# A change to a kernel

A Trainium2 kernel in raw Bass. Each change is traced through the code before it is run; then its result is given, and at the end why.

## The inputs

From the reference program:

~~~python
D_MODEL = 1024
BATCH = 1
SEQ = 512
DEPTH = 1
DEC_BATCH = 1
DEC_SEQ = 256
PAST_LEN = 128
HEAD_DIM = 64
N_HEADS_A = 8
N_HEADS_B = 8
N_KV_B = 2
WIDTH_A = N_HEADS_A * HEAD_DIM
WIDTH_B = N_HEADS_B * HEAD_DIM
KV_WIDTH_B = N_KV_B * HEAD_DIM
MIX_WIDTH = WIDTH_A + WIDTH_B
DILATED_PATTERNS = ((128, 1), (512, 4), (2048, 16))
GRID_W = 64
ROPE_THETA = 10000.0
Q_BLOCK = 128
LN_EPS = 1e-5
RMS_EPS = 1e-6
NEG_BIG = -1e30
DEEPNORM_ALPHA = (2.0 * DEPTH) ** 0.25
DEEPNORM_BETA = (8.0 * DEPTH) ** -0.25
IN_SIZES = (WIDTH_A, WIDTH_A, WIDTH_A, WIDTH_A, WIDTH_B, KV_WIDTH_B, KV_WIDTH_B, WIDTH_B)
IN_WIDTH = 4 * WIDTH_A + 2 * WIDTH_B + 2 * KV_WIDTH_B
IN_SPLITS = tuple(int(v) for v in np.cumsum(IN_SIZES)[:-1])
kernel_name = "hymba_dilated_gqa_axial_encoder"
_drawn_inputs = setup_inputs
def setup_inputs(seed: int = 0) -> dict:
    key = jax.random.key(seed)
    ks = jax.random.split(key, 8)
    x_prompt = jax.random.normal(ks[0], (BATCH, SEQ, D_MODEL), jnp.float32)
    x_sample = jax.random.normal(ks[1], (DEC_BATCH, DEC_SEQ, D_MODEL), jnp.float32)
    col_scale = np.concatenate([
        np.ones(WIDTH_A), np.ones(WIDTH_A), np.full(WIDTH_A, DEEPNORM_BETA), np.ones(WIDTH_A),
        np.ones(WIDTH_B), np.ones(KV_WIDTH_B), np.full(KV_WIDTH_B, DEEPNORM_BETA), np.ones(WIDTH_B),
    ]).astype(np.float32)
    w_in = jax.random.normal(ks[2], (DEPTH, D_MODEL, IN_WIDTH), jnp.float32) * (D_MODEL ** -0.5)
    w_in = w_in * jnp.asarray(col_scale)[None, None, :]
    w_out = jax.random.normal(ks[3], (DEPTH, MIX_WIDTH, D_MODEL), jnp.float32) * (MIX_WIDTH ** -0.5) * DEEPNORM_BETA
    q_norm = 1.0 + 0.02 * jax.random.normal(ks[4], (DEPTH, HEAD_DIM), jnp.float32)
    k_norm = 1.0 + 0.02 * jax.random.normal(ks[5], (DEPTH, HEAD_DIM), jnp.float32)
    ln_g = 1.0 + 0.02 * jax.random.normal(ks[6], (DEPTH, D_MODEL), jnp.float32)
    ln_b = 0.02 * jax.random.normal(ks[7], (DEPTH, D_MODEL), jnp.float32)
    return {"x_prompt": x_prompt, "x_sample": x_sample, "w_in": w_in, "w_out": w_out,
            "q_norm": q_norm, "k_norm": k_norm, "ln_g": ln_g, "ln_b": ln_b}
def setup_inputs(seed=0):
    import zlib
    import numpy as np
    out = dict(_drawn_inputs(seed))
    spreads = {}
    factors = {'q_norm': 27.684, 'k_norm': 22.899, 'ln_g': 7.48, 'ln_b': 7.843}
    for name, (base, spread) in spreads.items():
        noise = np.random.default_rng([zlib.crc32(name.encode()), seed]).standard_normal(out[name].shape)
        drawn = base * np.exp(spread * noise) if base else spread * noise
        out[name] = __import__('jax').numpy.asarray(drawn.astype(out[name].dtype))
    for name, factor in factors.items():
        out[name] = (out[name] * factor).astype(out[name].dtype)
    return out
~~~

## The kernel

This version passes the check below. Parts that the changes do not touch are left out, as marked.

~~~python
import math
from contextlib import ExitStack
import numpy as np
import concourse.bass as bass
from concourse import mybir
F32 = mybir.dt.float32
F32R = mybir.dt.float32r
ALU = mybir.AluOpType
ACT = mybir.ActivationFunctionType
AX = mybir.AxisListType
P = 128
D_MODEL = 1024
SEQ, DEC_SEQ = 512, 256
HEAD_DIM = 64
N_HEADS_A, N_HEADS_B, N_KV_B = 8, 8, 2
WIDTH_A, WIDTH_B, KV_WIDTH = N_HEADS_A * HEAD_DIM, N_HEADS_B * HEAD_DIM, N_KV_B * HEAD_DIM
DILATED_PATTERNS = ((128, 1), (512, 4), (2048, 16))
GRID_W = 64
ROPE_THETA = 10000.0
LN_EPS, RMS_EPS = 1e-5, 1e-6
ALPHA = 2.0 ** 0.25
SCALE = HEAD_DIM ** -0.5
NEG_BIG = -1e30
QT = SEQ // P
ST = DEC_SEQ // P
TILES = QT + ST
TOK = TILES * P
KT = D_MODEL // P
CW = 256
HPC = CW // HEAD_DIM
IN_WIDTH = 4 * WIDTH_A + 2 * WIDTH_B + 2 * KV_WIDTH
IN_CHUNKS, OUT_CHUNKS = IN_WIDTH // CW, D_MODEL // CW
COL = dict(qa=0, ka=WIDTH_A, va=2 * WIDTH_A, qb=3 * WIDTH_A, kb=3 * WIDTH_A + WIDTH_B,
           vb=3 * WIDTH_A + WIDTH_B + KV_WIDTH)
H_WIDTH = COL["vb"] + KV_WIDTH
CHUNKS = IN_CHUNKS + OUT_CHUNKS
ORDER = [10, 8, 11, 9, 12, 0, 2, 4, 6, 1, 3, 5, 7]
KEYS_B = 10
ALONE = 3
NORM, ROPE, VALUE, GATE = range(4)
KIND = {8: NORM, 9: NORM, 10: NORM, 11: GATE, 12: GATE, 0: ROPE, 1: ROPE, 2: ROPE, 3: ROPE,
        4: VALUE, 5: VALUE, 6: GATE, 7: GATE}
HOME = {10: COL["kb"], 8: COL["qb"], 9: COL["qb"] + CW, 11: 4, 12: 6, 0: 0, 1: CW, 2: 2 * CW, 3: 3 * CW,
        4: 4 * CW, 5: 5 * CW, 6: 0, 7: 2}
SLICES = KT // 2
RAW = 2
RING = 6
HEADS = N_HEADS_B + N_HEADS_A
UNITS = QT + 1
NU = HEADS * UNITS
GROUPS = QT // 2 + 1
PRING = 4
CONSTS_AFTER = 3
DVE_LOW_CHUNKS = (0, 1, 2, 3)
LAG = 3
STEPS = NU + LAG + 1
SPLIT_STEPS = (73, 75, 77, 79, 80, 81, 82)
OUT_IN_DRAIN = 4
BESIDE = ((0, 3), (5, 9), (55, 44), (62, 50), (65, 52), (72, 54))
MASK_W = (QT - 1) * P + SEQ
C_IDENT, C_MASK = 0, P
C_COSA = C_MASK + MASK_W
C_SINA = C_COSA + QT * HEAD_DIM
C_COSB = C_SINA + QT * HEAD_DIM
C_SINB = C_COSB + QT * HEAD_DIM
C_W = C_SINB + QT * HEAD_DIM
def shape_constants():
    c = np.zeros((P, C_W), np.float32)
    c[:, C_IDENT:C_IDENT + P] = np.eye(P, dtype=np.float32)
    dist = np.arange(P)[:, None] - np.arange(MASK_W)[None, :] + (QT - 1) * P
    count = sum(((dist % dil == 0) & (abs(dist) <= dil * (window // (2 * dil)))).astype(np.int64)
                for window, dil in DILATED_PATTERNS)
    c[:, C_MASK:C_MASK + MASK_W] = np.where(count > 0, np.log(np.maximum(count, 1)) / SCALE, NEG_BIG)
    def angles(pos, dim):
        inv = 1.0 / (np.float32(ROPE_THETA) ** (np.arange(0, dim, 2, dtype=np.float32) / np.float32(dim)))
        a = pos.astype(np.float32)[:, None] * inv.astype(np.float32)[None, :]
        a = np.concatenate([a, a], -1)
        sign = np.where(np.arange(dim) < dim // 2, -1.0, 1.0)
        return np.cos(a), np.sin(a) * sign
# ... lines 80 to 83 left out
    for at, table in ((C_COSA, cos_a), (C_SINA, sin_a), (C_COSB, cos_b), (C_SINB, sin_b)):
        c[:, at:at + QT * HEAD_DIM] = table.reshape(QT, P, HEAD_DIM).transpose(1, 0, 2).reshape(P, -1)
    return c
def head_columns(j):
    if j < N_HEADS_B:
        kv = j // (N_HEADS_B // N_KV_B)
        return (COL["qb"] + 64 * j, COL["kb"] + 64 * kv, COL["vb"] + 64 * kv,
                (WIDTH_A + 64 * j) // P, kv, False)
    h = j - N_HEADS_B
    return (COL["qa"] + 64 * h, COL["ka"] + 64 * h, COL["va"] + 64 * h, 64 * h // P, N_KV_B + h, True)
def head_rows(j):
    return slice(HEAD_DIM * (j % 2), HEAD_DIM * (j % 2 + 1))
def build(nc, x_prompt, x_sample, w_in, w_out, q_norm, k_norm, ln_g, ln_b, consts, y_prompt, y_sample):
    ctx = ExitStack()
    with ctx:
        def sb(name, shape, dt=F32):
            return ctx.enter_context(nc.sbuf_tensor(name, shape, dt))
        def sem(name):
            return ctx.enter_context(nc.semaphore(name))
        t_hi = sb("t_hi", [P, KT, TOK], F32R)
        t_lo = sb("t_lo", [P, KT, TOK], F32R)
        w_hi = sb("w_hi", [P, RING, 2, CW], F32R)
        w_lo = sb("w_lo", [P, RING, 2, CW], F32R)
# ... lines 107 to 115 left out
        raw = sb("raw", [P, RAW, 2, CW])
# ... lines 117 to 121 left out
        prob = sb("prob", [P, PRING, SEQ])
# ... lines 123 to 125 left out
        den = sb("den", [P, 2, TILES])
        norms = prob[:, 0, 0:2 * HEAD_DIM].rearrange("p (w d) -> p w d", w=2)
        ssq = sb("ssq", [P, 2, TILES, HPC])
        squares = tanh[:].rearrange("p (n c) -> p n c", c=CW)
# ... lines 130 to 136 left out
        stats = cst[:, C_COSB:C_COSB + TILES * OUT_CHUNKS * 6] \
            .rearrange("p (t c s) -> p t c s", c=OUT_CHUNKS, s=6)
        mv = cst[:, C_SINB:C_SINB + TILES * 2].rearrange("p (t s) -> p t s", s=2)
        lnr = cst[:, C_SINB + TILES * 2:C_SINB + TILES * 6].rearrange("p (t s) -> p t s", s=4)
        def table(at, t):
            k = t if t < QT else t - QT
            return cst[:, at + k * HEAD_DIM:at + (k + 1) * HEAD_DIM]
        bank = [ctx.enter_context(nc.psum_tensor(f"bank{i}", [P, 512], F32)) for i in range(8)]
        acc, s_ps, pt_ps, o_ps, t_ps = bank[0:2], bank[2:4], bank[4:6], bank[6], bank[7]
        x_loaded = [sem(f"x_loaded{t}") for t in range(TILES)]
        x_half_loaded, ident_loaded, consts_loaded = sem("x_half_loaded"), sem("ident_loaded"), sem("consts_loaded")
        norms_loaded = sem("norms_loaded")
        raw_loaded = [sem(f"raw_loaded{i}") for i in range(RAW)]
        hi_done = sem("w_hi_done")
        w_lo_pool, w_lo_dve = sem("w_lo_pool"), sem("w_lo_dve")
        tables_ready = sem("tables_ready")
        pool_consts = sem("pool_consts")
        xt_written, xt_hi, xt_lo = sem("xt_written"), sem("xt_hi"), sem("xt_lo")
        acc_ready = sem("acc_ready")
        act_evacuated, dve_evacuated = sem("act_evacuated"), sem("dve_evacuated")
        tanh_done = sem("tanh_done")
        products_ready, rope_added = sem("products_ready"), sem("rope_added")
        squared, summed, rstd_ready, normed = sem("squared"), sem("summed"), sem("rstd_ready"), sem("normed")
        pool_step, dve_step = sem("pool_step"), sem("dve_step")
        t_written, t_hi_done, t_lo_done = sem("t_written"), sem("t_hi_done"), sem("t_lo_done")
        v_split, keys_doubled = sem("v_split"), sem("keys_doubled")
        s_ready, s_masked = sem("s_ready"), sem("s_masked")
        exp_done = sem("exp_done")
        pt_ready, pt_hi_done, pt_lo_done = sem("pt_ready"), sem("pt_hi_done"), sem("pt_lo_done")
        pv_done, low_copied = sem("pv_done"), sem("low_copied")
        den_inverted, scaled, mixed = sem("den_inverted"), sem("scaled"), sem("mixed")
        mix_hi, mix_lo_pool, mix_lo_dve = sem("mix_hi"), sem("mix_lo_pool"), sem("mix_lo_dve")
        slice_used = sem("slice_used")
        xres_loaded = sem("xres_loaded")
        ln_loaded = sem("ln_loaded")
        stats_ready, ln_rstd, ln_normed, ln_scaled, y_ready = (
            sem("stats_ready"), sem("ln_rstd"), sem("ln_normed"), sem("ln_scaled"), sem("y_ready"))
        stored = sem("stored")
        block = ctx.enter_context(nc.Block())
        AHEAD = (IN_CHUNKS + 1) * SLICES + RAW
        def kind_of(c):
            return KIND[ORDER[c]] if c < IN_CHUNKS else None
        parts = [2 * (CW // P) if kind_of(c) == GATE else TILES for c in range(CHUNKS)]
        items = [(c, n) for c in range(CHUNKS) for n in range(parts[c])]
        index = {item: i for i, item in enumerate(items)}
        IN_ITEMS = index[(IN_CHUNKS, 0)]
        evac = []
        n_act = n_dve = n_rot = 0
        for c, n in items:
            n_rot += kind_of(c) in (NORM, ROPE)
            if kind_of(c) in (NORM, VALUE):
                n_act += 1
                evac.append((act_evacuated, n_act))
            elif kind_of(c) == ROPE:
                evac.append((products_ready, n_rot))
            else:
                n_dve += 1
                evac.append((dve_evacuated, n_dve))
        gates = [item for item in items if kind_of(item[0]) == GATE]
        ropes = [item for item in items if kind_of(item[0]) in (NORM, ROPE)]
        norm_chunks = [c for c in range(IN_CHUNKS) if kind_of(c) == NORM]
        beside = [item for item in items if ALONE <= item[0] < IN_CHUNKS]
        def items_before(u):
            for (u0, n0), (u1, n1) in zip(BESIDE, BESIDE[1:]):
                if u <= u1:
                    return n0 + (u - u0) * (n1 - n0) // (u1 - u0)
            return len(beside)
        def items_at(u):
            return beside[items_before(u):items_before(u + 1)]
        first_items = beside[:items_before(0)]
        assert BESIDE[-1][1] == len(beside)
        WIDE = 4
        def accumulator(i):
            return s_ps[i - IN_ITEMS - 2] if IN_ITEMS + 2 <= i < IN_ITEMS + WIDE else acc[i % 2]
        def last_in_bank(i):
            return {IN_ITEMS + WIDE: IN_ITEMS, IN_ITEMS + WIDE + 1: IN_ITEMS + 1}.get(i, i - 2)
        def chunk_end(list_, w_chunk):
            c = ORDER.index(w_chunk)
            return sum(1 for item in list_ if item[0] <= c)
        def copies_through(w_chunk):
            c = ORDER.index(w_chunk)
            return evac[index[(c, parts[c] - 1)]][1]
        def heads_chunk(j, what):
            if j < N_HEADS_B:
                return {"q": 8 + j // HPC, "k": KEYS_B, "v": KEYS_B}[what]
            return {"q": 0, "k": 2, "v": 4}[what] + (j - N_HEADS_B) // HPC
        def late_tiles(c, n):
            return range(n * TILES // parts[c], (n + 1) * TILES // parts[c])
        def slices_at(c, n):
            at = {1: [0], 3: [1], 5: [2, 3]} if parts[c] == TILES else {0: [0], 2: [1], 3: [2, 3]}
            return [(c + 1) * SLICES + s for s in at.get(n, [])]
        def on_dve(g):
            return g % 2 == 1 and (g // SLICES in DVE_LOW_CHUNKS)
        def low_taken(g):
            return (w_lo_dve if on_dve(g) else w_lo_pool), sum(1 for s in range(g + 1) if on_dve(s) == on_dve(g))
        def chunk_source(c):
            if c < IN_CHUNKS:
                w, at, order = w_in, ORDER[c] * CW, list(range(KT))
            else:
                w, at, order = w_out, (c - IN_CHUNKS) * CW, split_order
            return w[:, at:at + CW].rearrange("(k p) n -> p k n", p=P), order
        def x_rows(t):
            return x_prompt[t * P:(t + 1) * P, :] if t < QT else x_sample[(t - QT) * P:(t - QT + 1) * P, :]
        def y_rows(t):
            return y_prompt[t * P:(t + 1) * P, :] if t < QT else y_sample[(t - QT) * P:(t - QT + 1) * P, :]
        own_kv = [j == 0 or head_columns(j)[4] != head_columns(j - 1)[4] for j in range(HEADS)]
        def staging(j):
            return [("q", j)] + ([("k", j)] if own_kv[j] else []) + [("r", j)]
        steps = {u: [] for u in range(STEPS)}
        for j in range(HEADS - 1):
            for n, b in enumerate(staging(j + 1)):
                steps[UNITS * j + (0, 2, 3)[n]].append(b)
        first = staging(0)
        t_count = {}
        for b in first + [b for u in range(STEPS) for b in steps[u]]:
            t_count[b] = len(t_count)
        staged = [t_count[staging(j)[-1]] + 1 for j in range(HEADS)]
        split_order = [*range(N_HEADS_A // 2, KT), *range(N_HEADS_A // 2)]
        split_at = dict(zip(SPLIT_STEPS, split_order))
        def group_of(u):
            j, k = divmod(u, UNITS)
            return GROUPS * j + k // 2
        def groups_at(u):
            v = u - LAG - 1
            return [group_of(v)] if 0 <= v < NU and (v == NU - 1 or group_of(v + 1) != group_of(v)) else []
        def mixed_through(j):
            return GROUPS * (j + 1)
        def transposed_at(u):
            return group_of(u) % 2, u % UNITS % 2
        def norm_heads(c):
            return N_KV_B if ORDER[c] == KEYS_B else HPC
        @block.sync
        def _(sp):
            def load_slice(g):
                if g >= RAW:
                    sp.wait_ge(*low_taken(g - RAW))
                c, s = divmod(g, SLICES)
                source, order = chunk_source(c)
                k = order[2 * s]
                sp.dma_start(raw[:, g % RAW, :, :], source[:, k:k + 2, :]) \
                    .then_inc(raw_loaded[g % RAW], 16)
            sp.dma_start(h[:, 0, 0:D_MODEL // 2], x_rows(0)[:, 0:D_MODEL // 2]).then_inc(x_half_loaded, 16)
            sp.dma_start(h[:, 0, D_MODEL // 2:D_MODEL], x_rows(0)[:, D_MODEL // 2:D_MODEL]).then_inc(x_loaded[0], 16)
            for t in range(1, TILES):
                if t <= RAW:
                    load_slice(t - 1)
                sp.dma_start(h[:, t, 0:D_MODEL], x_rows(t)).then_inc(x_loaded[t], 16)
                if t == CONSTS_AFTER:
                    sp.dma_start(cst[:, P:C_W], consts[:, P:C_W]).then_inc(consts_loaded, 16)
            for g in range(RAW, AHEAD):
                load_slice(g)
            sp.wait_ge(t_written, staged[HEADS - 1])
            sp.wait_ge(v_split, HEADS // 2 + N_KV_B)
            for t in range(TILES):
                sp.dma_start(h[:, t, 0:D_MODEL], x_rows(t)).then_inc(xres_loaded, 16)
            for n, src in enumerate((ln_g, ln_b)):
                for k in range(2):
                    sp.dma_start(h[:, 2 * n + k, 2 * WIDTH_A:3 * WIDTH_A],
                                 src[None, k * 512:(k + 1) * 512].to_broadcast([P, 512])).then_inc(ln_loaded, 16)
            for g in range(AHEAD, CHUNKS * SLICES):
                load_slice(g)
            for t in range(TILES):
                for n in range(2):
                    sp.wait_ge(y_ready, 2 * t + n + 1)
                    cols = slice(n * 512, (n + 1) * 512)
                    sp.dma_start(y_rows(t)[:, cols], h[:, t, cols]).then_inc(stored, 16)
            sp.wait_ge(stored, 2 * 16 * TILES)
        @block.tensor
        def _(pe):
            def transpose_batch(dst, pieces):
                for n, src in enumerate(pieces):
                    ins = nc.tensor.transpose(dst[0:src.shape[-1], n * P:(n + 1) * P], src, ident)
                return ins
            def x_transposes(t):
                for b in range(2):
                    pe.wait_ge(x_half_loaded if t == b == 0 else x_loaded[t], 16)
                    i = 2 * t + b
                    if i >= 2:
                        pe.wait_ge(xt_lo, i - 1)
                    transpose_batch(pt_ps[i % 2], [h[:, t, (4 * b + n) * P:(4 * b + n + 1) * P] for n in range(4)]) \
                        .then_inc(xt_written, 1)
            def accumulate(c, n, m):
# ... lines 319 to 324 left out
                if n == 0 and m % 2 == 0:
                    pe.wait_ge(*low_taken(g))
                if c == IN_CHUNKS and n == 0:
                    if k >= N_HEADS_A // 2:
# ... lines 329 to 346 left out
                elif n == parts[c] - 1 and m % 2 == 1:
                    ins.then_inc(slice_used, 1)
            def project(c, n):
                for m in range(KT):
                    accumulate(c, n, m)
            def wide_tile(m):
                if m == 0:
                    pe.wait_ge(s_masked, NU)
                for n in range(WIDE):
                    accumulate(IN_CHUNKS, n, m)
            def t_batch(b):
                n = t_count[b]
                if n:
                    pe.wait_ge(t_lo_done, n)
                qc, kc, _, _, kv, _ = head_columns(b[1])
                if b[0] == "q":
                    pe.wait_ge(rope_added, chunk_end(ropes, heads_chunk(b[1], "q")))
                    pieces = [h[:, t, qc:qc + HEAD_DIM] for t in range(QT)]
                elif b[0] == "k":
                    pe.wait_ge(keys_doubled, kv + 1)
                    pieces = [k_two[:, t, :] for t in range(QT)]
                else:
                    pieces = [h[:, QT + t, qc:qc + HEAD_DIM] for t in range(ST)]
                    if own_kv[b[1]]:
                        pieces += [k_two[:, QT + t, :] for t in range(ST)]
                transpose_batch(t_ps, pieces).then_inc(t_written, 1)
# ... lines 373 to 392 left out
            def prob_transposes(u):
                pe.wait_ge(scaled, u + 1)
                if u >= 2:
                    pe.wait_ge(pt_lo_done, u - 1)
                transpose_batch(pt_ps[u % 2], [prob[:, u % PRING, n * P:(n + 1) * P] for n in range(4)]) \
                    .then_inc(pt_ready, 1)
# ... lines 399 to 417 left out
                    passes = [(o, v, hi), (o[0:HEAD_DIM], v[:, 0:HEAD_DIM], lo)]
                    last = n == keys - 1
                    for out, lhs, rhs in passes[::-1] if last else passes:
                        ins = nc.tensor.matmul(out, lhs, rhs, start=(n == 0 and rhs is hi), stop=(last and rhs is hi))
                ins.then_inc(pv_done, 1)
            pe.wait_ge(ident_loaded, 16)
            x_transposes(0)
            for t in range(TILES):
                if t + 1 < TILES:
                    x_transposes(t + 1)
                pe.wait_ge(xt_lo, 2 * t + 2)
                project(0, t)
            for c in range(1, ALONE):
                for n in range(parts[c]):
                    project(c, n)
            for b, item in zip(first, first_items):
                t_batch(b)
                project(*item)
            for u in range(STEPS):
                if u < NU:
                    scores(u)
                elif u < NU + OUT_IN_DRAIN:
                    wide_tile(u - NU)
                for b in steps[u]:
                    t_batch(b)
                if LAG <= u < NU + LAG:
                    prob_transposes(u - LAG)
                for g in groups_at(u):
                    values(g)
                for item in items_at(u):
                    project(*item)
            for m in range(OUT_IN_DRAIN, KT):
                wide_tile(m)
            for c in range(IN_CHUNKS, CHUNKS):
                for n in range(WIDE if c == IN_CHUNKS else 0, parts[c]):
                    project(c, n)
        def t_destination(b):
            j = b[1]
            kv = head_columns(j)[4]
            if b[0] == "q":
                return [(0, SEQ, q_st[0:HEAD_DIM, j % 2, 0:SEQ])]
            if b[0] == "k":
                return [(0, SEQ, k_hi[:, kv % 2, 0:SEQ])]
            out = [(0, DEC_SEQ, q_st[0:HEAD_DIM, j % 2, SEQ:TOK])]
            if own_kv[j]:
                out.append((DEC_SEQ, 2 * DEC_SEQ, k_hi[:, kv % 2, SEQ:TOK]))
            return out
        @block.scalar
        def _(act):
            act.dma_start(cst[:, 0:P], consts[:, 0:P]).then_inc(ident_loaded, 16)
            act.dma_start(norms[:, 0, :], q_norm[None, :].to_broadcast([P, HEAD_DIM])).then_inc(norms_loaded, 16)
            act.dma_start(norms[:, 1, :], k_norm[None, :].to_broadcast([P, HEAD_DIM])).then_inc(norms_loaded, 16)
            def weights_high(g):
                act.wait_ge(raw_loaded[g % RAW], 16 * (g // RAW + 1))
                if g >= RING:
                    c, s = divmod(g - RING, SLICES)
                    if s < SLICES - 1:
                        act.wait_ge(slice_used, (SLICES - 1) * c + s + 1)
                    else:
                        act.wait_ge(acc_ready, index[(c, parts[c] - 1)] + 1)
                nc.scalar.activation(w_hi[:, g % RING, :, :], raw[:, g % RAW, :, :], ACT.Copy).then_inc(hi_done, 1)
            def x_high(t):
                for b in range(2):
                    i = 2 * t + b
                    act.wait_ge(xt_written, i + 1)
                    nc.scalar.activation(t_hi[:, 4 * b:4 * b + 4, t * P:(t + 1) * P],
                                         pt_ps[i % 2][:].rearrange("p (n q) -> p n q", n=4), ACT.Copy) \
                        .then_inc(xt_hi, 1)
            def evacuate(c, n):
                i = index[(c, n)]
                kind = kind_of(c)
                if kind == ROPE:
                    return
                act.wait_ge(acc_ready, i + 1)
                if kind == GATE:
                    m = gates.index((c, n))
                    w = SEQ if n % 2 == 0 else DEC_SEQ
                    if m >= 1:
                        act.wait_ge(dve_evacuated, m)
                    if n == 0:
                        act.wait_ge(summed, TILES * sum(1 for d in norm_chunks if d < c))
                    nc.scalar.activation(tanh[:, 0:w], acc[i % 2][:, 0:w], ACT.Tanh, scale=0.5) \
                        .then_inc(tanh_done, 1)
                else:
                    at = HOME[ORDER[c]]
                    nc.scalar.activation(h[:, n, at:at + CW], acc[i % 2][:, 0:CW], ACT.Copy).then_inc(act_evacuated, 1)
            def t_high(b):
                n = t_count[b]
                act.wait_ge(t_written, n + 1)
                if b[0] in ("q", "k"):
                    j = b[1]
                    if j >= 2:
                        act.wait_ge(s_ready, UNITS * (j - 1))
                for a, z, dst in t_destination(b):
                    ins = nc.scalar.activation(dst, t_ps[0:dst.shape[0], a:z], ACT.Copy)
                ins.then_inc(t_hi_done, 1)
            def exps(u):
                j, k = divmod(u, UNITS)
                act.wait_ge(s_masked, u + 1)
                rows = [(k, 0, SEQ)] if k < QT else [(QT + t, t * DEC_SEQ, (t + 1) * DEC_SEQ) for t in range(ST)]
                for t, a, z in rows:
                    s = prob[:, u % PRING, a:z]
                    ins = nc.scalar.activation(s, s, ACT.Exp, scale=-1.0, bias=nmax[:, j % 2, t:t + 1],
                                               accum_out=den[:, j % 2, t:t + 1])
                ins.then_inc(exp_done, 1)
            def prob_high(u):
                act.wait_ge(pt_ready, u + 1)
                if group_of(u) >= 2:
                    act.wait_ge(pv_done, group_of(u) - 1)
                slot, place = transposed_at(u)
                nc.scalar.activation(p_hi[:, slot, place, :], pt_ps[u % 2][:], ACT.Copy).then_inc(pt_hi_done, 1)
            def copy_low(g):
                act.wait_ge(pv_done, g + 1)
                rows = head_rows(g // GROUPS)
                nc.scalar.activation(o_lo[rows, :], o_ps[HEAD_DIM:P, 0:2 * P], ACT.Copy).then_inc(low_copied, 1)
            def split_mixed(n):
                e = split_order[n]
                if n == 0:
                    act.wait_ge(acc_ready, IN_ITEMS)
                j = 2 * e - N_HEADS_A if e >= N_HEADS_A // 2 else 2 * e + N_HEADS_B
                act.wait_ge(mixed, mixed_through(j + 1))
                nc.scalar.activation(t_hi[:, e, :], mix_t[:, e, :], ACT.Copy).then_inc(mix_hi, 1)
            for g in range(2):
                weights_high(g)
            x_high(0)
            for g in range(2, 4):
                weights_high(g)
            for t in range(1, TILES):
                x_high(t)
                for g in slices_at(0, t):
                    weights_high(g)
                evacuate(0, t - 1)
            evacuate(0, TILES - 1)
            for c in range(1, ALONE):
                for n in range(parts[c]):
                    for g in slices_at(c, n):
                        weights_high(g)
                    evacuate(c, n)
            for b, (c, n) in zip(first, first_items):
                t_high(b)
                for g in slices_at(c, n):
                    weights_high(g)
                evacuate(c, n)
            for u in range(STEPS):
                for b in steps[u]:
                    t_high(b)
                if LAG <= u < NU + LAG:
                    prob_high(u - LAG)
                if u < NU:
                    exps(u)
                for g in groups_at(u):
                    copy_low(g)
                for c, n in items_at(u):
                    for g in slices_at(c, n):
                        weights_high(g)
                    evacuate(c, n)
                if u in split_at:
                    split_mixed(split_order.index(split_at[u]))
            split_mixed(KT - 1)
            for g in range((IN_CHUNKS + 1) * SLICES, CHUNKS * SLICES):
                weights_high(g)
            for t in range(TILES):
                act.wait_ge(ln_rstd, t + 1)
                r = h[:, t, 0:D_MODEL]
                nc.scalar.activation(r, r, ACT.Identity, scale=lnr[:, t, 0:1], bias=lnr[:, t, 1:2]) \
                    .then_inc(ln_normed, 1)
        @block.vector
        def _(dve):
            links = [0]
            def after(ins):
                links[0] += 1
                ins.then_inc(dve_step, 1)
                dve.wait_ge(dve_step, links[0])
# ... lines 591 to 600 left out
            def heads_of(ap):
                return ap.rearrange("p (m d) -> p m d", d=HEAD_DIM)
            def x_low(t):
                for b in range(2):
                    i = 2 * t + b
                    dve.wait_ge(xt_hi, i + 1)
                    at = t_hi[:, 4 * b:4 * b + 4, t * P:(t + 1) * P]
                    nc.vector.tensor_tensor(t_lo[:, 4 * b:4 * b + 4, t * P:(t + 1) * P],
                                            pt_ps[i % 2][:].rearrange("p (n q) -> p n q", n=4),
                                            at.bitcast(F32), ALU.subtract).then_inc(xt_lo, 1)
            def rotate(src, cos, sin, heads, block_w, n):
                if n >= 2:
                    dve.wait_ge(rope_added, n - 1)
                nc.vector.tensor_tensor(heads_of(tmp_c[:, n % 2, 0:heads * HEAD_DIM]), heads_of(src),
                                        cos[:, None, :].to_broadcast([P, heads, HEAD_DIM]), ALU.mult)
                ins = swap_halves(tmp_s[:, n % 2, 0:heads * HEAD_DIM], src, sin, heads, block_w)
                ins.then_inc(products_ready, 1)
            def sums(c, t):
                i = norm_chunks.index(c)
                n = i * TILES + t
                dve.wait_ge(squared, n + 1)
                m = norm_heads(c)
                nc.vector.reduce_sum(ssq[:, i % 2, t, 0:m], heads_of(squares[:, n % 2, 0:m * HEAD_DIM]), axis=AX.X) \
                    .then_inc(summed, 1)
            def norm_and_rotate(c, t):
                cos, sin = (cos_k, sin_k) if ORDER[c] == KEYS_B else (cos_b, sin_b)
                m = norm_heads(c)
                i = norm_chunks.index(c)
                dve.wait_ge(rstd_ready, i + 1)
                at = HOME[ORDER[c]]
                src = h[:, t, at:at + m * HEAD_DIM]
                k = t if t < QT else t - QT
                r = rstd[:, i % 2, t * HPC:t * HPC + m]
                after(nc.vector.tensor_tensor(heads_of(src), heads_of(src),
                                              r[:, :, None].to_broadcast([P, m, HEAD_DIM]), ALU.mult))
                rotate(src, cos[:, k, :], sin[:, k, :], m, HEAD_DIM // 2, ropes.index((c, t)))
            def evacuate(c, n):
                i = index[(c, n)]
                if kind_of(c) == GATE:
                    m = gates.index((c, n))
                    cols = slice(0, SEQ) if n % 2 == 0 else slice(SEQ, TOK)
                    w = cols.stop - cols.start
                    dve.wait_ge(tanh_done, m + 1)
                    nc.vector.scalar_tensor_tensor(
                        out=mix_t[:, HOME[ORDER[c]] + n // 2, cols], in0=tanh[:, 0:w], scalar=1.0,
                        in1=acc[i % 2][:, 0:w], op0=ALU.add, op1=ALU.mult).then_inc(dve_evacuated, 1)
                elif kind_of(c) == ROPE:
                    dve.wait_ge(acc_ready, i + 1)
                    rotate(acc[i % 2][:, 0:CW], table(C_COSA, n), table(C_SINA, n), HPC, HEAD_DIM,
                           ropes.index((c, n)))
# ... lines 651 to 667 left out
            def prob_low(u):
                dve.wait_ge(pt_hi_done, u + 1)
                slot, place = transposed_at(u)
                nc.vector.tensor_tensor(p_lo[:, slot, place, :], pt_ps[u % 2][:], p_hi[:, slot, place, :].bitcast(F32),
                                        ALU.subtract).then_inc(pt_lo_done, 1)
            def t_low(b):
                n = t_count[b]
                dve.wait_ge(t_hi_done, n + 1)
                for a, z, dst in t_destination(b):
                    if b[0] == "k" or a:
                        kv = head_columns(b[1])[4]
                        lo = k_lo[:, kv % 2, 0:SEQ] if b[0] == "k" else k_lo[:, kv % 2, SEQ:TOK]
                        ins = nc.vector.tensor_tensor(lo, t_ps[:, a:z], dst.bitcast(F32), ALU.subtract)
                    else:
                        low = q_st[HEAD_DIM:P, b[1] % 2, 0:SEQ] if b[0] == "q" else \
                            q_st[HEAD_DIM:P, b[1] % 2, SEQ:TOK]
                        ins = nc.vector.tensor_tensor(low, t_ps[0:HEAD_DIM, a:z], dst.bitcast(F32), ALU.subtract)
                ins.then_inc(t_lo_done, 1)
            def invert(u):
                j, k = divmod(u, UNITS)
                t = slice(k, k + 1) if k < QT else slice(QT, TILES)
                dve.wait_ge(exp_done, u + 1)
                nc.vector.reciprocal(den[:, j % 2, t], den[:, j % 2, t]).then_inc(den_inverted, 1)
            def mix(g):
                j, k = divmod(g, GROUPS)
                rows = head_rows(j)
                dve.wait_ge(low_copied, g + 1)
                o = o_lo[rows, :]
                after(nc.vector.tensor_tensor(o, o_ps[0:HEAD_DIM, 0:2 * P], o, ALU.add))
                gate = mix_t[rows, head_columns(j)[3], 2 * P * k:2 * P * (k + 1)]
                nc.vector.tensor_tensor(gate, o, gate, ALU.mult).then_inc(mixed, 1)
            def weights_low(g):
                if on_dve(g):
                    dve.wait_ge(hi_done, g + 1)
                    nc.vector.tensor_tensor(w_lo[:, g % RING, :, :], raw[:, g % RAW, :, :],
                                            w_hi[:, g % RING, :, :].bitcast(F32), ALU.subtract).then_inc(w_lo_dve, 1)
            def mixed_low(n):
                e = split_order[n]
                dve.wait_ge(mix_hi, n + 1)
                nc.vector.tensor_tensor(t_lo[:, e, :], mix_t[:, e, :], t_hi[:, e, :].bitcast(F32), ALU.subtract) \
                    .then_inc(mix_lo_dve, 1)
            nc.vector.memset(zero[:], 0.0)
            nc.vector.memset(half[:], -0.5).then_inc(pool_consts, 1)
            x_low(0)
            for g in range(SLICES):
                weights_low(g)
            dve.wait_ge(consts_loaded, 16)
            dve.wait_ge(norms_loaded, 32)
            for w, cos, sin in ((1, cos_k[:], sin_k[:]), (0, cos_b, sin_b)):
                g = norms[:, w, :]
                nc.vector.tensor_tensor(cos, cos_b, g[:, None, :].to_broadcast([P, QT, HEAD_DIM]), ALU.mult)
                q = HEAD_DIM // 4
                for k in range(4):
                    o = k ^ 1
                    nc.vector.tensor_tensor(sin[:, :, k * q:(k + 1) * q], sin_b[:, :, k * q:(k + 1) * q],
                                            g[:, None, o * q:(o + 1) * q].to_broadcast([P, QT, q]), ALU.mult) \
                        .then_inc(tables_ready, 1)
                dve.wait_ge(tables_ready, 4 if w else 8)
            for t in range(1, TILES):
                x_low(t)
                for g in slices_at(0, t):
                    weights_low(g)
                sums(0, t - 1)
            sums(0, TILES - 1)
            def after_projection(c, n):
                for g in slices_at(c, n):
                    weights_low(g)
                if kind_of(c) == NORM:
                    sums(c, n)
                if kind_of(c - 1) == NORM:
                    for t in late_tiles(c, n):
                        norm_and_rotate(c - 1, t)
                evacuate(c, n)
            for c in range(1, ALONE):
                for n in range(parts[c]):
                    after_projection(c, n)
            for b, item in zip(first, first_items):
                t_low(b)
                after_projection(*item)
            for u in range(STEPS):
                if 1 <= u < NU + 1:
                    invert(u - 1)
                if u < NU:
                    mask_max(u)
                for b in steps[u]:
                    t_low(b)
                if LAG <= u < NU + LAG:
                    prob_low(u - LAG)
                for g in groups_at(u):
                    mix(g)
                for item in items_at(u):
                    after_projection(*item)
                if split_at.get(u, KT) < N_HEADS_A // 2:
                    mixed_low(split_order.index(split_at[u]))
            mixed_low(KT - 1)
            def residual(c, t):
                i = index[(IN_CHUNKS + c, t)]
                r = h[:, t, c * CW:(c + 1) * CW]
                dve.wait_ge(acc_ready, i + 1)
                after(nc.vector.scalar_tensor_tensor(out=r, in0=r, scalar=ALPHA, in1=accumulator(i)[:, 0:CW],
                                                     op0=ALU.mult, op1=ALU.add))
                nc.vector.bn_stats(stats[:, t, c, :], r).then_inc(dve_evacuated, 1)
                if c == OUT_CHUNKS - 1:
                    dve.wait_ge(*evac[i])
                    nc.vector.bn_aggr(mv[:, t, :], stats[:, t, :, :]).then_inc(stats_ready, 1)
            def affine(t):
                dve.wait_ge(ln_normed, t + 1)
                r = h[:, t, 0:512]
                after(nc.vector.tensor_tensor(r, r, h[:, 0, 2 * WIDTH_A:3 * WIDTH_A], ALU.mult))
                nc.vector.tensor_tensor(r, r, h[:, 2, 2 * WIDTH_A:3 * WIDTH_A], ALU.add).then_inc(y_ready, 1)
                dve.wait_ge(ln_scaled, t + 1)
                r = h[:, t, 512:D_MODEL]
                nc.vector.tensor_tensor(r, r, h[:, 3, 2 * WIDTH_A:3 * WIDTH_A], ALU.add).then_inc(y_ready, 1)
            dve.wait_ge(xres_loaded, 16 * TILES)
            dve.wait_ge(ln_loaded, 64)
# ... lines 783 to 787 left out
            for t in range(TILES - 2, TILES):
                affine(t)
        @block.gpsimd
        def _(pool):
            links = [0]
            def after(ins):
                links[0] += 1
                ins.then_inc(pool_step, 1)
                pool.wait_ge(pool_step, links[0])
            def inverse_root(out, v, y, power):
                after(nc.gpsimd.tensor_tensor(y, v, power, ALU.pow))
                return newton(out, v, y)
            def newton(out, v, y):
                after(nc.gpsimd.tensor_tensor(out, y, y, ALU.mult))
                after(nc.gpsimd.tensor_tensor(out, out, v, ALU.mult))
                after(nc.gpsimd.tensor_scalar(out, out, -0.5, 1.5, ALU.mult, ALU.add))
                return nc.gpsimd.tensor_tensor(out, out, y, ALU.mult)
            def weights_low(g):
                if on_dve(g):
                    return
                pool.wait_ge(hi_done, g + 1)
                nc.gpsimd.tensor_tensor(w_lo[:, g % RING, :, :], raw[:, g % RAW, :, :],
                                        w_hi[:, g % RING, :, :].bitcast(F32), ALU.subtract).then_inc(w_lo_pool, 1)
            def square(c, t):
                n = norm_chunks.index(c) * TILES + t
                m = norm_heads(c)
                pool.wait_ge(*evac[index[(c, t)]])
                if t == 0:
                    before = sum(1 for g in gates if g[0] < c)
                    if before:
                        pool.wait_ge(dve_evacuated, before)
                if n >= 2:
                    pool.wait_ge(summed, n - 1)
                at = HOME[ORDER[c]]
                src = h[:, t, at:at + m * HEAD_DIM]
                nc.gpsimd.tensor_tensor(squares[:, n % 2, 0:m * HEAD_DIM], src, src, ALU.mult).then_inc(squared, 1)
            def head_views(c, t):
                i, m = norm_chunks.index(c), norm_heads(c)
                flat = slice(t * HPC, t * HPC + m)
                return ssq[:, i % 2, t, 0:m], rstd[:, i % 2, flat], scr[:, flat], half[:, 0:m]
            def head_power(c, t):
                i = norm_chunks.index(c)
                pool.wait_ge(summed, i * TILES + t + 1)
                v, _, y, power = head_views(c, t)
                after(nc.gpsimd.tensor_scalar(v, v, 1.0 / HEAD_DIM, RMS_EPS, ALU.mult, ALU.add))
                after(nc.gpsimd.tensor_tensor(y, v, power, ALU.pow))
            def head_rstd(c):
                i, m = norm_chunks.index(c), norm_heads(c)
                if i >= 2:
                    pool.wait_ge(products_ready, (i - 1) * TILES)
                out, y = (a.rearrange("p (t m) -> p t m", m=HPC)[:, :, 0:m] for a in (rstd[:, i % 2, :], scr[:]))
                newton(out, ssq[:, i % 2, :, 0:m], y).then_inc(rstd_ready, 1)
            def add_rotation(c, t):
                n = ropes.index((c, t))
                m = norm_heads(c)
                pool.wait_ge(products_ready, n + 1)
                if ORDER[c] in (0, 1, 2, 3):
                    pool.wait_ge(xt_written, 2 * TILES)
                at = HOME[ORDER[c]]
                nc.gpsimd.tensor_tensor(h[:, t, at:at + m * HEAD_DIM], tmp_c[:, n % 2, 0:m * HEAD_DIM],
                                        tmp_s[:, n % 2, 0:m * HEAD_DIM], ALU.add).then_inc(rope_added, 1)
# ... lines 849 to 859 left out
            def double_keys(j):
                kc, kv, is_a = head_columns(j)[1], *head_columns(j)[4:6]
                pool.wait_ge(rope_added, chunk_end(ropes, heads_chunk(j, "k")))
                if kv:
                    before = max(i for i in range(j) if own_kv[i])
                    pool.wait_ge(t_written, t_count[("r", before)] + 1)
                out = k_two[:].rearrange("p t (n d) -> p t n d", n=2)
                nc.gpsimd.tensor_scalar(out, h[:, :, None, kc:kc + HEAD_DIM].to_broadcast([P, TILES, 2, HEAD_DIM]),
                                        1.0, 0.0, ALU.mult, ALU.add).then_inc(keys_doubled, 1)
            def scale(u):
                j, k = divmod(u, UNITS)
                pool.wait_ge(den_inverted, u + 1)
                rows = [(k, 0, SEQ)] if k < QT else [(QT + t, t * DEC_SEQ, (t + 1) * DEC_SEQ) for t in range(ST)]
                for t, a, z in rows:
                    s = prob[:, u % PRING, a:z]
                    ins = nc.gpsimd.tensor_scalar(s, s, den[:, j % 2, t:t + 1], 0.5, ALU.mult, ALU.mult)
                ins.then_inc(scaled, 1)
            def mixed_low(n):
                e = split_order[n]
                pool.wait_ge(mix_hi, n + 1)
                nc.gpsimd.tensor_tensor(t_lo[:, e, :], mix_t[:, e, :], t_hi[:, e, :].bitcast(F32), ALU.subtract) \
                    .then_inc(mix_lo_pool, 1)
# ... lines 882 to 884 left out
            for t in range(TILES):
                for g in slices_at(0, t):
                    weights_low(g)
                square(0, t)
# ... lines 889 to 891 left out
            head_rstd(0)
            def beside_projection(c, n):
                for g in slices_at(c, n):
                    weights_low(g)
                if kind_of(c) == NORM:
                    square(c, n)
                    if n:
                        head_power(c, n - 1)
                if kind_of(c - 1) == NORM:
                    for t in late_tiles(c, n):
                        add_rotation(c - 1, t)
                if kind_of(c) == NORM and n == TILES - 1:
                    head_power(c, n)
                    head_rstd(c)
                if kind_of(c) == ROPE:
                    add_rotation(c, n)
            for c in range(1, ALONE):
                for n in range(parts[c]):
                    beside_projection(c, n)
            double_keys(0)
            for item in first_items:
                beside_projection(*item)
            split_values(0)
            for u in range(STEPS):
                j, k = divmod(u, UNITS)
                if 1 <= u < NU + 1:
                    scale(u - 1)
                for item in items_at(u):
                    beside_projection(*item)
                if j + 1 < HEADS and own_kv[j + 1] and k == 0:
                    double_keys(j + 1)
                if 0 < j < HEADS and own_kv[j] and k == 2:
                    split_values(j)
                if split_at.get(u, 0) >= N_HEADS_A // 2:
                    mixed_low(split_order.index(split_at[u]))
            for g in range((IN_CHUNKS + 1) * SLICES, CHUNKS * SLICES):
                weights_low(g)
            def scale_second_half(t):
                pool.wait_ge(ln_normed, t + 1)
                r = h[:, t, 512:D_MODEL]
                nc.gpsimd.tensor_tensor(r, r, h[:, 1, 2 * WIDTH_A:3 * WIDTH_A], ALU.mult).then_inc(ln_scaled, 1)
            pool.wait_ge(ln_loaded, 64)
            for t in range(TILES):
# ... lines 935 to 944 left out
def kernel(**inputs):
# ... lines 946 to 959 left out
    args = [nc.dram_tensor(n, a.shape, F32, kind="ExternalInput").ap() for n, a in arrays.items()]
    args += [nc.dram_tensor(n, (s, D_MODEL), F32, kind="ExternalOutput").ap()
# ... lines 962 to 966 left out
~~~

## The check

Each version is built for the chip and then run in the instruction-level simulator with its race detector on. The run must end, and the outputs must be finite and agree with the reference within bounds. A version can fail by a data race, a semaphore race, a deadlock, NaN or inf, wrong values, a read of memory that it has not written, or a refusal by the build. The simulator fills memory that was never written with NaN and refuses most reads of bytes that still belong to an earlier tile.

## Change 1, to the kernel above

~~~diff
--- before.py
+++ after.py
@@ -50,7 +50,8 @@
 NU = HEADS * UNITS
 GROUPS = QT // 2 + 1
 PRING = 4
-CONSTS_AFTER = 3
+CONSTS_AFTER = 2
+EARLY_LOADS = {1: (0, 1, 2, 3)}
 DVE_LOW_CHUNKS = (0, 1, 2, 3)
 LAG = 3
 STEPS = NU + LAG + 1
@@ -146,7 +147,7 @@
         x_loaded = [sem(f"x_loaded{t}") for t in range(TILES)]
         x_half_loaded, ident_loaded, consts_loaded = sem("x_half_loaded"), sem("ident_loaded"), sem("consts_loaded")
         norms_loaded = sem("norms_loaded")
-        raw_loaded = [sem(f"raw_loaded{i}") for i in range(RAW)]
+        raw_loaded = [sem(f"raw_loaded{i}") for i in range(SLICES)]
         hi_done = sem("w_hi_done")
         w_lo_pool, w_lo_dve = sem("w_lo_pool"), sem("w_lo_dve")
         tables_ready = sem("tables_ready")
@@ -196,6 +197,9 @@
         ropes = [item for item in items if kind_of(item[0]) in (NORM, ROPE)]
         norm_chunks = [c for c in range(IN_CHUNKS) if kind_of(c) == NORM]
         beside = [item for item in items if ALONE <= item[0] < IN_CHUNKS]
+        own_kv = [j == 0 or head_columns(j)[4] != head_columns(j - 1)[4] for j in range(HEADS)]
+        def staging(j):
+            return [("q", j)] + ([("k", j)] if own_kv[j] else []) + [("r", j)]
         def items_before(u):
             for (u0, n0), (u1, n1) in zip(BESIDE, BESIDE[1:]):
                 if u <= u1:
@@ -203,7 +207,8 @@
             return len(beside)
         def items_at(u):
             return beside[items_before(u):items_before(u + 1)]
-        first_items = beside[:items_before(0)]
+        first_items = beside[items_before(0) - len(staging(0)):items_before(0)]
+        alone = [item for item in items if 1 <= item[0] < ALONE] + beside[:items_before(0) - len(staging(0))]
         assert BESIDE[-1][1] == len(beside)
         WIDE = 4
         def accumulator(i):
@@ -225,6 +230,11 @@
         def slices_at(c, n):
             at = {1: [0], 3: [1], 5: [2, 3]} if parts[c] == TILES else {0: [0], 2: [1], 3: [2, 3]}
             return [(c + 1) * SLICES + s for s in at.get(n, [])]
+        def raw_slot(g):
+            at = prob[:, g, :].rearrange("p (k c) -> p k c", k=2) if RAW <= g < SLICES else raw[:, g % RAW, :, :]
+            return at
+        def raw_arrival(g):
+            return (raw_loaded[g], 16) if g < SLICES else (raw_loaded[g % RAW], 16 * (1 + (g - SLICES) // RAW + 1))
         def on_dve(g):
             return g % 2 == 1 and (g // SLICES in DVE_LOW_CHUNKS)
         def low_taken(g):
@@ -239,9 +249,6 @@
             return x_prompt[t * P:(t + 1) * P, :] if t < QT else x_sample[(t - QT) * P:(t - QT + 1) * P, :]
         def y_rows(t):
             return y_prompt[t * P:(t + 1) * P, :] if t < QT else y_sample[(t - QT) * P:(t - QT + 1) * P, :]
-        own_kv = [j == 0 or head_columns(j)[4] != head_columns(j - 1)[4] for j in range(HEADS)]
-        def staging(j):
-            return [("q", j)] + ([("k", j)] if own_kv[j] else []) + [("r", j)]
         steps = {u: [] for u in range(STEPS)}
         for j in range(HEADS - 1):
             for n, b in enumerate(staging(j + 1)):
@@ -268,22 +275,21 @@
         @block.sync
         def _(sp):
             def load_slice(g):
-                if g >= RAW:
-                    sp.wait_ge(*low_taken(g - RAW))
+                if g >= SLICES:
+                    sp.wait_ge(*low_taken(g - RAW if g >= SLICES + RAW else g - SLICES))
                 c, s = divmod(g, SLICES)
                 source, order = chunk_source(c)
                 k = order[2 * s]
-                sp.dma_start(raw[:, g % RAW, :, :], source[:, k:k + 2, :]) \
-                    .then_inc(raw_loaded[g % RAW], 16)
+                sp.dma_start(raw_slot(g), source[:, k:k + 2, :]).then_inc(raw_arrival(g)[0], 16)
             sp.dma_start(h[:, 0, 0:D_MODEL // 2], x_rows(0)[:, 0:D_MODEL // 2]).then_inc(x_half_loaded, 16)
             sp.dma_start(h[:, 0, D_MODEL // 2:D_MODEL], x_rows(0)[:, D_MODEL // 2:D_MODEL]).then_inc(x_loaded[0], 16)
             for t in range(1, TILES):
-                if t <= RAW:
-                    load_slice(t - 1)
+                for g in EARLY_LOADS.get(t, ()):
+                    load_slice(g)
                 sp.dma_start(h[:, t, 0:D_MODEL], x_rows(t)).then_inc(x_loaded[t], 16)
                 if t == CONSTS_AFTER:
                     sp.dma_start(cst[:, P:C_W], consts[:, P:C_W]).then_inc(consts_loaded, 16)
-            for g in range(RAW, AHEAD):
+            for g in range(SLICES, AHEAD):
                 load_slice(g)
             sp.wait_ge(t_written, staged[HEADS - 1])
             sp.wait_ge(v_split, HEADS // 2 + N_KV_B)
@@ -427,9 +433,8 @@
                     x_transposes(t + 1)
                 pe.wait_ge(xt_lo, 2 * t + 2)
                 project(0, t)
-            for c in range(1, ALONE):
-                for n in range(parts[c]):
-                    project(c, n)
+            for item in alone:
+                project(*item)
             for b, item in zip(first, first_items):
                 t_batch(b)
                 project(*item)
@@ -468,14 +473,14 @@
             act.dma_start(norms[:, 0, :], q_norm[None, :].to_broadcast([P, HEAD_DIM])).then_inc(norms_loaded, 16)
             act.dma_start(norms[:, 1, :], k_norm[None, :].to_broadcast([P, HEAD_DIM])).then_inc(norms_loaded, 16)
             def weights_high(g):
-                act.wait_ge(raw_loaded[g % RAW], 16 * (g // RAW + 1))
+                act.wait_ge(*raw_arrival(g))
                 if g >= RING:
                     c, s = divmod(g - RING, SLICES)
                     if s < SLICES - 1:
                         act.wait_ge(slice_used, (SLICES - 1) * c + s + 1)
                     else:
                         act.wait_ge(acc_ready, index[(c, parts[c] - 1)] + 1)
-                nc.scalar.activation(w_hi[:, g % RING, :, :], raw[:, g % RAW, :, :], ACT.Copy).then_inc(hi_done, 1)
+                nc.scalar.activation(w_hi[:, g % RING, :, :], raw_slot(g), ACT.Copy).then_inc(hi_done, 1)
             def x_high(t):
                 for b in range(2):
                     i = 2 * t + b
@@ -548,11 +553,10 @@
                     weights_high(g)
                 evacuate(0, t - 1)
             evacuate(0, TILES - 1)
-            for c in range(1, ALONE):
-                for n in range(parts[c]):
-                    for g in slices_at(c, n):
-                        weights_high(g)
-                    evacuate(c, n)
+            for c, n in alone:
+                for g in slices_at(c, n):
+                    weights_high(g)
+                evacuate(c, n)
             for b, (c, n) in zip(first, first_items):
                 t_high(b)
                 for g in slices_at(c, n):
@@ -699,7 +703,7 @@
             def weights_low(g):
                 if on_dve(g):
                     dve.wait_ge(hi_done, g + 1)
-                    nc.vector.tensor_tensor(w_lo[:, g % RING, :, :], raw[:, g % RAW, :, :],
+                    nc.vector.tensor_tensor(w_lo[:, g % RING, :, :], raw_slot(g),
                                             w_hi[:, g % RING, :, :].bitcast(F32), ALU.subtract).then_inc(w_lo_dve, 1)
             def mixed_low(n):
                 e = split_order[n]
@@ -738,9 +742,8 @@
                     for t in late_tiles(c, n):
                         norm_and_rotate(c - 1, t)
                 evacuate(c, n)
-            for c in range(1, ALONE):
-                for n in range(parts[c]):
-                    after_projection(c, n)
+            for item in alone:
+                after_projection(*item)
             for b, item in zip(first, first_items):
                 t_low(b)
                 after_projection(*item)
@@ -806,7 +809,7 @@
                 if on_dve(g):
                     return
                 pool.wait_ge(hi_done, g + 1)
-                nc.gpsimd.tensor_tensor(w_lo[:, g % RING, :, :], raw[:, g % RAW, :, :],
+                nc.gpsimd.tensor_tensor(w_lo[:, g % RING, :, :], raw_slot(g),
                                         w_hi[:, g % RING, :, :].bitcast(F32), ALU.subtract).then_inc(w_lo_pool, 1)
             def square(c, t):
                 n = norm_chunks.index(c) * TILES + t
@@ -905,9 +908,8 @@
                     head_rstd(c)
                 if kind_of(c) == ROPE:
                     add_rotation(c, n)
-            for c in range(1, ALONE):
-                for n in range(parts[c]):
-                    beside_projection(c, n)
+            for item in alone:
+                beside_projection(*item)
             double_keys(0)
             for item in first_items:
                 beside_projection(*item)
~~~

### Trace

1. The diff, in order.
- Constants: `CONSTS_AFTER` goes from 3 to 2, and `EARLY_LOADS = {1: (0, 1, 2, 3)}` is new.
- `raw_loaded` grows from 2 to 4 semaphores (`SLICES` = 8 // 2 = 4).
- `own_kv` and `staging` move up. `first_items` is redefined and `alone` is new.
- `raw_slot(g)` and `raw_arrival(g)` are new. Slices 2 and 3 go to `prob[:, 2, :]` and `prob[:, 3, :]`.
- SP: `load_slice` gets a new wait, slot and semaphore. Four slices load before `x_rows(1)`.
- PE, ACT, DVE, Pool: the loops over chunks 1 and 2 become loops over `alone`. `weights_high` and both `weights_low` read `raw_slot(g)`, and `weights_high` waits on `raw_arrival(g)`.

2. Constants load. Does an earlier `cst[:, P:C_W]` DMA touch anything live? ACT loads columns 0 to P and SP the rest, so they are disjoint. DVE waits `consts_loaded` 16 before multiplying its tables. `stats`, `mv` and `lnr` alias the cos and sin tables only in the final phase. The load carries no wait of its own, so moving it one x tile earlier orders nothing differently for its consumers.

3. The item lists. `staging(0)` is q, k, r because `own_kv[0]` is true, so its length is 3. `items_before(0)` takes the first pair (0,3),(5,9): 3 + 0 = 3. Thus `first_items = beside[0:3]`, as before, and `alone` is chunks 1 and 2 plus `beside[:0]`, which is empty. All four engines run the same sequence as before. `own_kv` needs only `head_columns`, a module function, and `HEADS`; `staging` precedes its use. The list hunks change no schedule.

4. Shapes of the new slots. `prob` is [P, 4, 512] F32. `prob[:, g, :]` with "p (k c) -> p k c", k=2, gives [P, 2, 256], the shape of `raw[:, g % RAW, :, :]` and of the DMA source `source[:, k:k + 2, :]`. Indices 2 and 3 lie within PRING = 4. It is SBUF in F32, legal for an SP DMA, an ACT Copy, a VectorE subtract and a GpSimd subtract.

5. Semaphore values in `raw_arrival`.
- g=0..3: `raw_loaded[g]`, 16.
- g=4: `raw_loaded[0]`, 16*(1+0+1) = 32. g=5: `raw_loaded[1]`, 32. g=6: index 0, 48.
- Middle, g=30: index 0, 16*(1+13+1) = 240. Increments on index 0 come from g=0 and then 4, 6, ..., 30, which is 1+14 = 15 DMAs, 240.
- Last, g=67: 16*(1+31+1) = 528. Index 1 has g=1 and 5, 7, ..., 67, which is 1+32 = 33 DMAs, 528.
Semaphores 2 and 3 get one DMA each. The counts agree.

6. Can two DMAs on one semaphore be in flight together, which the Trainium skill warns can meet a wait early? g=4 is issued after `low_taken(0)`. That increment follows `hi_done` 1, which follows ACT's wait for `raw_loaded[0]` 16. So g=0 has fully landed and been awaited. g=6 waits `low_taken(6 - 2)` = slice 4 in the same way. No two overlap on an index.

7. Slot reuse in `raw`. g=4 overwrites `raw[0]`, last used by g=0: the wait is `low_taken(4 - SLICES)` = slice 0. g=5 waits slice 1. g=6 (>= SLICES + RAW) waits slice 4, g=7 slice 5. Each low pass runs after the high copy of its slice, so both readers are finished. `low_taken(0)` is `w_lo_pool` 1 and `low_taken(1)` is `w_lo_dve` 1. Slices 2 and 3 no longer wait, since they have their own bytes.

8. First use of `prob` 2 and 3 as staging. `norms` is `prob[:, 0, 0:2 * HEAD_DIM]`, slot 0, so ACT's two norm DMAs are disjoint from slots 2 and 3. The readers are ACT (after `raw_loaded[2]` and `raw_loaded[3]`), Pool for g=2 and DVE for g=3 (g odd, chunk 0), each after `hi_done` g+1. The DMA write precedes every read. Lines 107 to 136 are partly left out, so another alias of `prob` cannot be excluded there; the printed lines show only `norms`.

9. Is a late staging read raced by the attention write into `prob` at u=2 or u=3? `mask_max` is left out; the exps wait on `s_masked` and read `prob[:, u % PRING, a:z]`, so slots 2 and 3 are filled then.
- ACT's reads: DVE waits `hi_done` 4 in `weights_low(3)`, long before.
- Pool's read of slot 2: PE waits `low_taken(2)`, `w_lo_pool` 2, before chunk 0's matmul m=4. Later PE work raises `acc_ready`, which ACT and, in the rope and gate paths, DVE wait for directly or through `tanh_done`. Chunks 3 and 4 of `ORDER` are 9 and 12; chunk 1 (8) and chunk 2 (11, a gate) pass through `tanh_done` to DVE before u=0.
- DVE's read of slot 3 raised `w_lo_dve` 2, which PE awaits before chunk 0, and that chain returns to DVE by the same gate.
The overwrite is therefore ordered after both readers by real semaphores, independent of `mask_max`'s own waits.

10. Deadlock at the start. SP issues both halves of x0, slices 0 to 3, x1, x2, constants, x3 to x5, none waiting. Then g=4 waits slice 0's low pass, which needs ACT's `weights_high(0)`. ACT runs slices 0, 1, `x_high(0)`, 2, 3; slices 2 and 3 used to need low passes of 0 and 1 and now need only their DMAs. DVE runs `x_low(0)` and slices 1 and 3. The Pool lines 882 to 884 before its loop are left out, but inside `weights_low` Pool waits only for `hi_done`. ACT meets `weights_high(6)` at t=5, waiting `slice_used` 1 from `project(0, 5)`; that reuses acc bank 1 from item 3, which ACT evacuated at t=4, so PE can reach it. No cycle forms.

11. Ring and tail. `w_hi` and `w_lo` still use `g % RING` with the same `slice_used` and `acc_ready` waits. SP starts the remaining loop at SLICES instead of RAW, so slices 2 and 3 are loaded once, and AHEAD = 14*4+2 = 58 still exceeds that start; slices 58 to 67 follow. Two semaphores are added, beside the 256 on the core, of which some are reserved.

12. Weighing. No printed path gives a fault. The riskiest new access is Pool's read of `prob[:, 2, :]` for slice 2 against the later attention write; PE's `pe.wait_ge(*low_taken(g))`, followed by the acc_ready and `tanh_done` chain to DVE, closes it. What remains is a hidden alias of `prob` in the omitted declarations. The expected result is a pass.

Verdict before the run: it passes the check (chance of passing: 92 in 100).

### Result

The version passed the check.

## Why change 1 passed

A near version deadlocked:

~~~text
DeadlockException: Deadlock detected!
simulate(): machine quiescent with 47 timeline(s) still parked — deadlock:
  core 0 I-4230: parked on SemWait { wait: SyncWait { sync_type: semaphore, id: 151, ant_name: Some("slice_used"), wait_mode: sem_ge_imm, wait_value: Some(10), wait_reg: None }, receive_overhead_ns: 8 }
  core 0 I-5300: parked on SemWait { wait: SyncWait { sync_type: semaphore, id: 126, ant_name: Some("squared"), wait_mode: sem_ge_imm, wait_value: Some(18), wait_reg: None }, receive_overhead_ns: 7 }
[cut]
~~~

From that version to this one (the hunks that bear on the fault; 10 others are left out):

~~~diff
--- before.py
+++ after.py
@@ -57,5 +58,5 @@
 SPLIT_STEPS = (73, 75, 77, 79, 80, 81, 82)
 OUT_IN_DRAIN = 4
-BESIDE = ((0, 5), (5, 11), (55, 44), (62, 50), (65, 52), (72, 54))
+BESIDE = ((0, 3), (5, 9), (55, 44), (62, 50), (65, 52), (72, 54))
 MASK_W = (QT - 1) * P + SEQ
 C_IDENT, C_MASK = 0, P
@@ -204,5 +208,6 @@
         def items_at(u):
             return beside[items_before(u):items_before(u + 1)]
-        first_items = beside[:items_before(0)]
+        first_items = beside[items_before(0) - len(staging(0)):items_before(0)]
+        alone = [item for item in items if 1 <= item[0] < ALONE] + beside[:items_before(0) - len(staging(0))]
         assert BESIDE[-1][1] == len(beside)
         WIDE = 4
@@ -428,7 +434,6 @@
                 pe.wait_ge(xt_lo, 2 * t + 2)
                 project(0, t)
-            for c in range(1, ALONE):
-                for n in range(parts[c]):
-                    project(c, n)
+            for item in alone:
+                project(*item)
             for b, item in zip(first, first_items):
                 t_batch(b)
@@ -549,9 +554,8 @@
                 evacuate(0, t - 1)
             evacuate(0, TILES - 1)
-            for c in range(1, ALONE):
-                for n in range(parts[c]):
-                    for g in slices_at(c, n):
-                        weights_high(g)
-                    evacuate(c, n)
+            for c, n in alone:
+                for g in slices_at(c, n):
+                    weights_high(g)
+                evacuate(c, n)
             for b, (c, n) in zip(first, first_items):
                 t_high(b)
@@ -739,7 +743,6 @@
                         norm_and_rotate(c - 1, t)
                 evacuate(c, n)
-            for c in range(1, ALONE):
-                for n in range(parts[c]):
-                    after_projection(c, n)
+            for item in alone:
+                after_projection(*item)
             for b, item in zip(first, first_items):
                 t_low(b)
@@ -906,7 +909,6 @@
                 if kind_of(c) == ROPE:
                     add_rotation(c, n)
-            for c in range(1, ALONE):
-                for n in range(parts[c]):
-                    beside_projection(c, n)
+            for item in alone:
+                beside_projection(*item)
             double_keys(0)
             for item in first_items:
~~~

The near version most easily breaks where three engines pair two lists. PE, ACT and DVE run `zip(first, first_items)`, and `zip` stops at the shorter list; `first` is `staging(0)`, 3 entries. There `BESIDE` began with `(0, 5)` and `first_items = beside[:items_before(0)]` held 5, so items (3,3) and (3,4) were dropped by PE, ACT and DVE. Pool's `for item in first_items` kept them. `items_at(0)` then began at index 5, item (3,5).

The message fits. ACT at (3,5) calls `weights_high(18)`: `divmod(12, 4)` gives c=3, s=0, a wait of 3*3+0+1 = 10 on `slice_used`. PE raises it only in item (3,5), likely parked on a bank whose earlier item was never evacuated (those lines are left out). DVE's `sums(3, 5)` waits `squared` 2*6+5+1 = 18. Pool had 15 squares, 12 plus three. By the printed constants it stops in (3,3) before the square: `weights_low(17)` waits `hi_done` 18, and ACT, which skipped `weights_high(17)` with that item, had raised only 17.

Here `first_items = beside[items_before(0) - len(staging(0)):items_before(0)]` has exactly 3 entries, `alone` carries any earlier ones, and every engine loops over both. With `(0, 3)` the list is `beside[0:3]` and no item is lost. The kernel before the change was protected by `(0, 3)` alone. The rule comes from the code.

On a chip. No chip run of this version is shown, and a pass in the simulator leaves that open.

The trace in hindsight. The forecast was right. Step 3 decided it: `staging(0)` has 3 entries and `first_items` is `beside[0:3]`, so nothing is dropped, though it did not say that `zip` would truncate a longer list.

Step 9 is false in a detail: "which PE awaits before chunk 0". PE waits inside chunk 0, under `n == 0 and m % 2 == 0`, likely at m=6 for slice 3; the ordering still holds. The step also sends chunk 1 (8) through `tanh_done`, which is false: chunk 1 is NORM, and before u=0 only the gate, chunk 2, raises `tanh_done`, which is enough for the chain.

The counts in steps 5, 6, 7, 10 and 11 recount correctly, 15 and 33 DMAs included. Steps 8 and 9 rest partly on left-out lines, `mask_max` and the declarations left out among lines 107 to 136; the pass settles that doubt for the simulator only. Step 10 also leaves unseen Pool lines.

To carry over. When a list is consumed by `zip` on some engines and by a plain loop on another, compare its length with its partner's for the constants in force, and check that every engine handles the same items.
